# A change to a kernel

A Trainium2 kernel in raw Bass. Each change is traced through the code before it is run; then its result is given, and at the end why.

## The inputs

From the reference program:

~~~python
D_MODEL = 1024
BATCH = 1
SEQ = 256
DEPTH = 2
DEC_BATCH = 1
DEC_SEQ = 2048
PAST_LEN = 128
GRID_W = 64
HEAD_DIM = 64
EPS = 1e-6
NEG = -1e30
NA_HEADS = 8
NA_WIN_H = 8
NA_WIN_W = 16
WB_HEADS = 8
WB_KV_HEADS = 2
WB_WINDOW = 128
WB_BLOCK = 128
T5_BUCKETS = 32
T5_MAX_DIST = 128
MLA_HEADS = 16
MLA_Q_RANK = 256
MLA_KV_RANK = 128
MLA_NOPE = 64
MLA_ROPE = 32
MLA_V = 64
ROPE_THETA = 10000.0
MLA_QBLOCK = 128
NA_W = NA_HEADS * HEAD_DIM
WB_QW = WB_HEADS * HEAD_DIM
WB_KVW = WB_KV_HEADS * HEAD_DIM
EVEN_MIX = NA_W + WB_QW
EVEN_IN = 3 * NA_W + WB_QW + 2 * WB_KVW + EVEN_MIX
ODD_MIX = MLA_HEADS * MLA_V
ODD_IN = MLA_Q_RANK + MLA_KV_RANK + MLA_ROPE + ODD_MIX
N_EVEN = (DEPTH + 1) // 2
N_ODD = DEPTH // 2
kernel_name = "hybrid_natten_swa_mla_encoder"
_drawn_inputs = setup_inputs
def setup_inputs(seed: int = 0) -> dict:
    key = jax.random.key(seed)
    ks = jax.random.split(key, 21)
    D = D_MODEL
    def nrm(k, shape, s):
        return jax.random.normal(k, shape, jnp.float32) * s
    return {
        "x_prompt": nrm(ks[0], (BATCH, SEQ, D), 1.0),
        "x_sample": nrm(ks[1], (DEC_BATCH, DEC_SEQ, D), 1.0),
        "c_prompt": nrm(ks[2], (BATCH, D), 1.0),
        "c_sample": nrm(ks[3], (DEC_BATCH, D), 1.0),
        "ada_w": nrm(ks[4], (DEPTH, D, 3 * D), 0.5 * D ** -0.5),
        "ada_b": nrm(ks[5], (DEPTH, 3 * D), 0.02),
        "norm_g": 1.0 + nrm(ks[6], (DEPTH, D), 0.02),
        "t5_bias": nrm(ks[7], (T5_BUCKETS, WB_HEADS), 0.1),
        "ev_w_in": nrm(ks[8], (N_EVEN, D, EVEN_IN), D ** -0.5),
        "na_rpb": nrm(ks[9], (N_EVEN, NA_HEADS, 2 * NA_WIN_H - 1, 2 * NA_WIN_W - 1), 0.1),
        "wb_sink": nrm(ks[10], (N_EVEN, WB_HEADS), 0.5),
        "ev_w_out": nrm(ks[11], (N_EVEN, EVEN_MIX, D), EVEN_MIX ** -0.5),
        "mla_w_in": nrm(ks[12], (N_ODD, D, ODD_IN), D ** -0.5),
        "mla_q_norm": 1.0 + nrm(ks[13], (N_ODD, MLA_Q_RANK), 0.02),
        "mla_w_qb": nrm(ks[14], (N_ODD, MLA_Q_RANK, MLA_HEADS * (MLA_NOPE + MLA_ROPE)), MLA_Q_RANK ** -0.5),
        "mla_kv_norm": 1.0 + nrm(ks[15], (N_ODD, MLA_KV_RANK), 0.02),
        "mla_w_kvb": nrm(ks[16], (N_ODD, MLA_KV_RANK, MLA_HEADS * (MLA_NOPE + MLA_V)), MLA_KV_RANK ** -0.5),
        "mla_w_out": nrm(ks[17], (N_ODD, ODD_MIX, D), ODD_MIX ** -0.5),
        "final_g": 1.0 + nrm(ks[18], (D,), 0.02),
    }
def setup_inputs(seed=0):
    import zlib
    import numpy as np
    out = dict(_drawn_inputs(seed))
    spreads = {}
    factors = {'ada_b': 6.11,
     'norm_g': 8.0,
     't5_bias': 8.0,
     'na_rpb': 8.0,
     'wb_sink': 8.0,
     'mla_q_norm': 8.0,
     'mla_kv_norm': 8.0,
     'final_g': 2.9}
    for name, (base, spread) in spreads.items():
        noise = np.random.default_rng([zlib.crc32(name.encode()), seed]).standard_normal(out[name].shape)
        drawn = base * np.exp(spread * noise) if base else spread * noise
        out[name] = __import__('jax').numpy.asarray(drawn.astype(out[name].dtype))
    for name, factor in factors.items():
        out[name] = (out[name] * factor).astype(out[name].dtype)
    return out
~~~

## The kernel

This version passes the check below. Parts that the changes do not touch are left out, as marked.

~~~python
from contextlib import ExitStack
import numpy as np
import concourse.bass as bass
from concourse import mybir
FP32 = mybir.dt.float32
FP32R = mybir.dt.float32r
ALU = mybir.AluOpType
ACT = mybir.ActivationFunctionType
AX = mybir.AxisListType
P = 128
D = 1024
KT = D // P
SEQ_S, SEQ_P = 2048, 256
TOK = SEQ_S + SEQ_P
NT = TOK // P
NT_S = SEQ_S // P
CH = 512
# ... lines 18 to 21 left out
HD = 64
# ... lines 23 to 29 left out
RELS = 511
PAIRS = 8
Q_RANK, KV_RANK, ROPE = 256, 128, 32
MLA_K = 64 + ROPE
MLA_SCALE = float((64 + ROPE) ** -0.5)
QW = 1024
NKT = NT_S
# ... lines 37 to 85 left out
    for lo, hi in ((0, NT_S), (NT_S, NT)):
# ... lines 87 to 92 left out
def dram_ap(base, offset, pattern):
    return bass.AP(tensor=base.tensor, offset=offset, ap=pattern)
PIECES = 6
class Modulation:
    RING = 3
    def __init__(self, nc, a, m, ctx):
        sb = lambda n, s: ctx.enter_context(nc.sbuf_tensor(f"mod_{n}", s, FP32))
        sem = lambda n: ctx.enter_context(nc.semaphore(f"s_mod_{n}"))
# ... lines 101 to 104 left out
        self.w = sb("w", [P, self.RING, KT, CH])
        self.bias = sb("bias", [2, self.RING, CH])
        self.rows = sb("rows", [2, 2, CH])
        self.row_ps = [ctx.enter_context(nc.psum_tensor(f"mod_row{i}", [2, CH], FP32)) for i in range(2)]
        self.spread_ps = ctx.enter_context(nc.psum_tensor("mod_spread", [P, 2, CH], FP32))
# ... lines 110 to 115 stand in the diff
            sp.wait_ge(self.row_done, n - self.RING + 1)
            sp.wait_ge(self.row_read, n - self.RING + 1)
        sp.dma_start(self.w[:, slot], self.a["ada_w"][n]).then_inc(self.w_in[slot], 16)
        sp.dma_start(self.bias[:, slot], dram_ap(self.a["ada_b"], n * CH, [[0, 2], [1, CH]])).then_inc(self.w_in[slot], 16)
    def multiply(self, pe, n, ks):
        if ks[0] == 0:
            pe.wait_ge(self.w_in[n % self.RING], 32 * (n // self.RING + 1))
# ... lines 123 to 136 left out
    def spread(self, pe, n):
# ... lines 138 to 148 left out
    def keep_columns(self, dve, n):
# ... lines 150 to 152 left out
        at = slice(4 * (piece % 2), 4 * (piece % 2) + 4)
        src = self.spread_ps[:, 0, 0:8].rearrange("p (f b) -> p f b", b=2)
# ... lines 155 to 168 left out
def setup_stage(nc, a, m, mod):
    with ExitStack() as ctx:
        sb = lambda n, s: ctx.enter_context(nc.sbuf_tensor(n, s, FP32))
        sem = lambda n: ctx.enter_context(nc.semaphore(n))
        ps = lambda n, s: ctx.enter_context(nc.psum_tensor(n, s, FP32))
        c_cols = sb("c_cols", [P, KT, 2])
        ones = sb("ones_setup", [2, P])
        zeros = sb("zeros_setup", [P, 960])
        onehot = sb("onehot_sb", [32, RELS])
        t5 = sb("t5_sb", [32, 8])
        t5_rel = sb("t5_rel", [8, RELS])
        t5_ps = ps("t5_ps", [8, RELS])
        small_in = sem("s_small_in")
# ... lines 182 to 187 stand in the diff
        @block.sync
        def _(sp):
            sp.sem_inc(m.started, 1)
            for dst, src in smalls:
                sp.dma_start(dst[:], src).then_inc(small_in, 16)
# ... lines 193 to 200 left out
        def _(act):
# ... lines 202 to 212 left out
            src = t5_rel[:, :].rearrange("h (o r) -> h o r", o=1).broadcast_to([8, P, RELS])
# ... lines 214 to 246 left out
def norm_stage(nc, a, m, mod):
    SPAN = NT // PIECES
    KS = [range(0, 3), range(3, 6), range(6, KT)]
    with ExitStack() as ctx:
        sb = lambda n, s: ctx.enter_context(nc.sbuf_tensor(n, s, FP32))
        sem = lambda n: ctx.enter_context(nc.semaphore(n))
# ... lines 253 to 323 left out
def project_stage(nc, a, m, name, passes):
    RING = 3
    COLS = 512
    RUNS = [(p, c) for p in range(len(passes)) for c in range(NCH)]
    ITEMS = []
# ... lines 329 to 341 left out
    before = [sum(tiles[:n]) for n in range(len(RUNS) + 1)]
    stores = [16 * sum(tiles[i] for i in range(n, -1, -2)) for n in range(len(RUNS))]
    with ExitStack() as ctx:
        sb = lambda n, s, d=FP32: ctx.enter_context(nc.sbuf_tensor(f"{name}_{n}", s, d))
        sem = lambda n: ctx.enter_context(nc.semaphore(f"{name}_{n}"))
# ... lines 347 to 350 left out
        ps = [ctx.enter_context(nc.psum_tensor(f"{name}_ps{i}", [P, CH], FP32)) for i in range(8)]
        raw_in, hi_done, lo_done, step_done, result_done = sem("raw_in"), sem("hi"), sem("lo"), sem("step"), sem("result")
        stored = [sem(f"stored{i}") for i in range(2)]
        block = ctx.enter_context(nc.Block())
        def parts(i):
            kind, n, k = ITEMS[i]
# ... lines 357 to 359 left out
            c0, w = CHUNKS[RUNS[n][1]]
            slot = (n * KT + k) % RING
            return m.hT[:, k, c0:c0 + w], x_hi[:, slot, 0:w], x_lo[:, slot, 0:w]
        @block.sync
        def _(sp):
            def weights(p):
# ... lines 366 to 371 stand in the diff
                for f in range(tiles[n]):
                    sp.wait_ge(result_done, before[n] + f + 1)
                    dst = passes[p][4](f, c)
                    src = result[:, f, 0:width(n, f)]
                    if len(dst.shape) == 3:
                        src = src.rearrange("p (j d) -> p j d", d=dst.shape[-1])
                    sp.dma_start(dst, src).then_inc(stored[n % 2], 16)
# ... lines 379 to 405 left out
        def _(act):
            def evacuate(n):
                _, _, func, scale, _ = passes[RUNS[n][0]]
# ... lines 409 to 411 left out
                for f in range(tiles[n]):
                    nc.scalar.activation(result[:, f, 0:width(n, f)], ps[(before[n] + f) % 8][:, 0:width(n, f)], func,
                                         scale=scale).then_inc(result_done, 1)
            for i, (kind, n, k) in enumerate(ITEMS):
# ... lines 416 to 419 left out
                src, hi, _ = parts(i)
# ... lines 421 to 425 left out
        def _(dve):
            for i in range(len(ITEMS)):
                src, hi, lo = parts(i)
                dve.wait_ge(hi_done, i + 1)
                nc.vector.tensor_tensor(lo, src, hi.bitcast(FP32), ALU.subtract).then_inc(lo_done, 1)
def layer0_passes(a, m):
    columns = lambda dst: lambda f, c: dst[f, :, CHUNKS[c][0]:CHUNKS[c][0] + CHUNKS[c][1]]
    w = a["ev_w"]
    passes = []
    for i, (dst, func, scale) in enumerate(((m.na_q, ACT.Copy, HD ** -0.5), (m.na_k, ACT.Copy, 1.0), (m.na_g, ACT.Silu, 1.0),
                                            (m.wb_q, ACT.Copy, HD ** -0.5), (m.wb_g, ACT.Silu, 1.0))):
# ... lines 437 to 442 left out
def layer1_passes(a, m):
    columns = lambda p: lambda f, c: m.gateT[4 * p + f, :, CHUNKS[c][0]:CHUNKS[c][0] + CHUNKS[c][1]]
    return [(a["mla_w_gate"][p], 4 * P, ACT.Silu, 1.0, columns(p)) for p in range(2)]
def local_stage(nc, a, m, window):
    name = "wb" if window else "na"
    PB = 2
# ... lines 449 to 452 left out
    UNITS = [(h, *u) for h in range(2) for u in head_units]
# ... lines 454 to 458 left out
    with ExitStack() as ctx:
        sb = lambda n, s: ctx.enter_context(nc.sbuf_tensor(f"{name}_{n}", s, FP32))
        sem = lambda n: ctx.enter_context(nc.semaphore(f"{name}_{n}"))
# ... lines 462 to 485 left out
        out_ps = [ps(f"out{i}", [P, CH]) for i in range(2)]
        bias_in, qk_in, vg_in = [[sem(f"{n}{i}") for i in range(PB)] for n in ("bias_in", "qk_in", "vg_in")]
        table_done = sem("table")
        scores_done, biased_done, neg_done = sem("scores"), sem("biased"), sem("neg")
        exp_done, recip_done, probs_done = sem("exp"), sem("recip"), sem("probs")
        sum_done = sem("sum") if window else None
        transposed, probsT_done, pv_done = sem("transp"), sem("probsT"), sem("pv")
        mixed_done, stored = sem("mixed"), [sem(f"stored{i}") for i in range(PB)]
# ... lines 494 to 692 left out
        sb = lambda n, s, d=FP32: ctx.enter_context(nc.sbuf_tensor(f"{name}_{n}", s, d))
# ... lines 694 to 699 left out
        gated = sb("gated", [P, D])
# ... lines 701 to 705 left out
        out_ps = [ps(f"out{i}", [P, D]) for i in range(2)]
# ... lines 707 to 710 left out
        hi_done, lo_done = sem("hi"), sem("lo")
        out_done, gated_done, x_done = sem("out"), sem("gated"), sem("x")
        ss_done, rms_done, rstd_done, xn_done = sem("ss"), sem("rms"), sem("rstd"), sem("xn")
        xT_done, hT_done = (None, None) if final else (sem("xT"), sem("hT"))
        stored = [sem(f"stored{i}") for i in range(SR)]
# ... lines 716 to 848 left out
def latent_stage(nc, a, m):
    with ExitStack() as ctx:
        sb = lambda n, s, d=FP32: ctx.enter_context(nc.sbuf_tensor(f"lt_{n}", s, d))
# ... lines 852 to 857 left out
        ones = sb("ones", [P, P])
# ... lines 859 to 861 left out
        turn = sb("turn", [ROPE, 2, CH])
# ... lines 863 to 868 left out
        w_in, lat_in, ones_done = sem("w_in"), sem("lat_in"), sem("ones")
        lat_done, rope_done, raw_done, sq_done = sem("lat"), sem("rope"), sem("raw"), sem("sq")
        ss_done, rms_done, rstd_done, lat_out = sem("ss"), sem("rms"), sem("rstd"), sem("lat_out")
        turn_done = sem("turn")
# ... lines 873 to 888 left out
            def sums(c):
                n = CHUNKS[c][1]
                pe.wait_ge(sq_done, 3 * c + 3)
                if c >= 1:
                    pe.wait_ge(rms_done, 2 * c)
                nc.tensor.matmul(ss_ps[0][:, 0:n], ones[:], sq[:, 0, 0:n], start=True, stop=False)
                nc.tensor.matmul(ss_ps[0][:, 0:n], ones[:], sq[:, 1, 0:n], start=False, stop=True).then_inc(ss_done, 1)
                nc.tensor.matmul(ss_ps[1][:, 0:n], ones[:], sq[:, 2, 0:n], start=True, stop=True).then_inc(ss_done, 1)
# ... lines 897 to 929 left out
        def _(dve):
            nc.vector.memset(ones[:], 1.0).then_inc(ones_done, 1)
            dve.wait_ge(w_in, 48)
            for c, (c0, n) in enumerate(CHUNKS):
# ... lines 934 to 953 left out
                for f in range(3):
                    nc.vector.scalar_tensor_tensor(latT[f][:, c0:c0 + n], latT[f][:, c0:c0 + n], gain[:, f:f + 1],
                                                   rstd[:, f // 2, 0:n], ALU.mult, ALU.mult).then_inc(lat_out, 1)
def mla_stage(nc, a, m):
    ROW = MLA_K
    NU = 1 + 2 * NKT
    LAG = 2
    UNITS = [(0, 0)] + [(1 + x, k) for x in range(2) for k in range(NKT)]
    LAST = [0, NKT, 2 * NKT]
# ... lines 963 to 971 stand in the diff
    N_TASKS = len(TASKS)
    PROJ = 3 * NCH
    by_act = [1 if t[0] in "kqv" else 0 for t in TASKS]
    by_dve = [3 if t[0] == "q" else 1 for t in TASKS]
    act_to = np.cumsum(by_act).tolist()
    dve_to = np.cumsum(by_dve).tolist()
    A_ALL, D_ALL = act_to[-1], dve_to[-1]
    FIRST, LAST_STEP = 1 + (PROJ + 1) // 2, NU - 4
    POINT_TASKS = [[[] for _ in range(4)] for _ in range(NU + LAG)]
    for i in range(N_TASKS):
        if i < PROJ:
            at = 4 * (1 + i // 2) + 1 + 2 * (i % 2)
        elif i < N_TASKS - 1:
            at = 4 * FIRST + (i - PROJ) * 4 * (LAST_STEP + 1 - FIRST) // (N_TASKS - 1 - PROJ)
        else:
# ... lines 987 to 995 stand in the diff
        ps = lambda n, s: ctx.enter_context(nc.psum_tensor(f"ml_{n}", s, FP32))
        w_q = sb("w_q", [P, 2, P])
        w_k, w_v = sb("w_k", [P, HD]), sb("w_v", [P, HD])
        rope = sb("rope", [P, TOK])
        q_hi = [sb(f"q_hi{h}", [ROW + 1, TOK], FP32R) for h in range(2)]
# ... lines 1001 to 1042 stand in the diff
            for dst, src in ((w_k, "mla_w_k"), (w_q, "mla_w_q"), (w_v, "mla_w_v")):
                sp.dma_start(dst[:], a[src][0]).then_inc(w_in, 16)
            sp.dma_start(rope[HD:P], a["rope_q"]).then_inc(rope_in, 16)
            for h in range(2):
                sp.dma_start(k_hi[h][HD:MLA_K].bitcast(FP32), m.kr_dram[0]).then_inc(kr_in, 16)
                sp.dma_start(k_lo[h][HD:MLA_K].bitcast(FP32), m.kr_dram[1]).then_inc(kr_in, 16)
            def weights(H):
                sp.wait_ge(started, 1)
                sp.wait_ge(prep_mm, (H - 1) * N_TASKS + (PROJ + MM0))
                for dst, src in ((w_q, "mla_w_q"), (w_k, "mla_w_k"), (w_v, "mla_w_v")):
                    sp.dma_start(dst[:], a[src][H]).then_inc(w_in, 16)
            def rows(H, s):
                sp.wait_ge(rows_read, H + 1)
                sp.dma_start(q_hi[s][ROW:ROW + 1, 0:SEQ_S].bitcast(FP32), peak_rows[0:NT_S].bitcast(FP32))\
# ... lines 1057 to 1097 stand in the diff
                for done, value in last:
                    pool.wait_ge(done, value)
            def rotate_sum(H, c):
                turnover()
                n = CHUNKS[c][1]
                pool.wait_ge(rot_hi, H * NCH + (max(c - 1, 0) + HI0))
# ... lines 1104 to 1107 left out
            def rotate_lo(H, s, c):
                c0, n = CHUNKS[c]
# ... lines 1110 to 1115 left out
            def prepare(H, s):
                for kind, *c in TASKS[0:PROJ]:
                    if kind == "q":
                        rotate_sum(H, c[0])
                        rotate_lo(H, s, c[0])
            def gated(H, g):
                w = WIDTH[g]
# ... lines 1123 to 1143 stand in the diff
                                rotate_sum(H + 1, TASKS[i][1])
# ... lines 1145 to 1156 stand in the diff
            with pool.Fori(0, PAIRS - 1) as j:
                head(j, 1, True)
                head(j + 1, 0, True)
            head(PAIRS - 1, 1, False)
            gated(2 * PAIRS - 1, NG - 1)
        @block.tensor
        def _(pe):
            def mm(dst, lhsT, rhs, start, stop):
                return nc.tensor.matmul(dst, lhsT, rhs, start=start, stop=stop)
            def task(H, s, i):
                kind, *at = TASKS[i]
                dst = aux[(s + i) % 2]
                if i >= 2:
                    pe.wait_ge(prep_dve, H * D_ALL + (dve_to[i - 2] + DVE0))
                    if by_act[i - 2]:
                        pe.wait_ge(prep_act, H * A_ALL + act_to[i - 2])
                else:
                    pe.wait_ge(prep_dve, H * D_ALL + (i - 1 + DVE0))
                if i == FIRST_PEAK:
                    pe.wait_ge(prep_act, H * A_ALL + act_to[2 * NCH - 1])
                    pe.wait_ge(rot_hi, H * NCH + (NCH + HI0))
                if kind == "k":
                    c0, n = CHUNKS[at[0]]
                    last = mm(dst[0:HD, 0:n], w_k[:], m.kvlat[:, c0:c0 + n], True, True)
                elif kind == "q":
                    c0, n = CHUNKS[at[0]]
                    for r in range(2):
                        last = mm(dst[:, 0:n], w_q[:, r], m.qlat[:, r, c0:c0 + n], r == 0, r == 1)
                elif kind == "v":
                    c0, n = CHUNKS[at[0]]
                    for t in range(n // P):
                        last = mm(dst[:, t * HD:(t + 1) * HD], m.kvlat[:, c0 + t * P:c0 + (t + 1) * P], w_v[:], True, True)
                elif kind == "pp":
                    for t in range(2):
                        last = mm(dst[:, t * SEQ_P:(t + 1) * SEQ_P], q_hi[s][0:MLA_K, SEQ_S + t * P:SEQ_S + (t + 1) * P],
                                  k_hi[s][0:MLA_K, SEQ_S:TOK], True, True)
                elif kind == "s":
                    t, c = at
                    last = mm(dst[:], q_hi[s][0:MLA_K, t * P:(t + 1) * P], k_hi[s][0:MLA_K, c * CH:(c + 1) * CH],
                              True, True)
                else:
                    pe.wait_ge(neg_done, H * 2 + 2)
                    last = nc.tensor.transpose(dst[0:NT, 0:P], negpeak[:], m.ident[:])
                last.then_inc(prep_mm, 1)
            def score(H, s, n, half):
# ... lines 1202 to 1205 left out
                dst = scores[(s * NU + n) % 2]
                if half == 0:
                    pe.wait_ge(exp_done, H * (2 * NU) + (2 * (n - 1) + EXP0))
                if n == 0:
                    c, w, kt, q0 = half * SEQ_P, SEQ_P, NT_S + half, SEQ_S
                else:
                    c, w, kt = half * CH, CH, UNITS[n][1]
                    q0 = TOKEN0[UNITS[n][0]] + c
                keys, qs = slice(kt * P, (kt + 1) * P), slice(q0, q0 + w)
                mm(dst[:, c:c + w], k_hi[s][:, keys], q_hi[s][:, qs], True, False)
                mm(dst[:, c:c + w], k_hi[s][:, keys], q_lo[s][:, qs], False, False)
# ... lines 1217 to 1248 stand in the diff
                            task(H + 1, 1 - s, i)
            pe.sem_inc(prep_mm, MM0)
            pe.sem_inc(pv_done, PV0)
            pe.wait_ge(w_in, 48)
            for i in range(N_TASKS):
                if i == FIRST_PEAK:
# ... lines 1255 to 1270 stand in the diff
                    return
                c0, n = CHUNKS[at[0]]
# ... lines 1273 to 1279 stand in the diff
                    nc.scalar.activation(k_hi[s][0:HD, c0:c0 + n], src[0:HD, 0:n], ACT.Copy).then_inc(prep_act, 1)
                else:
                    nc.scalar.activation(q_hi[s][0:HD, c0:c0 + n], src[0:HD, 0:n], ACT.Copy, scale=MLA_SCALE)\
                      .then_inc(prep_act, 1)
            def rotated_hi(H, s, c):
                c0, n = CHUNKS[c]
# ... lines 1286 to 1288 left out
            def head(j, s, prepared):
                H = j * 2 + s
                for step in range(NU + LAG):
                    n = step
                    if n < NU:
                        w = CH if n == 0 else QW
# ... lines 1295 to 1302 stand in the diff
                            task(H + 1, 1 - s, i)
                        for i in STEP_TASKS[step - 1] if step else []:
                            if TASKS[i][0] == "q":
# ... lines 1306 to 1315 stand in the diff
                    rotated_hi(0, 0, TASKS[i][1])
            head(0, 0, True)
            with act.Fori(0, PAIRS - 1) as j:
                head(j, 1, True)
                head(j + 1, 0, True)
            head(PAIRS - 1, 1, False)
        @block.vector
# ... lines 1323 to 1329 stand in the diff
                src = aux[(s + i) % 2]
                dve.wait_ge(prep_mm, H * N_TASKS + (i + 1 + MM0))
                if kind in "kqv":
                    c0, n = CHUNKS[at[0]]
                if kind == "q":
                    dve.wait_ge(rot_done, H * NCH + (max(at[0] - 1, 0) + ROT0))
                    for i2, r in enumerate((HD, MLA_K)):
                        nc.vector.tensor_tensor(turn[HD:MLA_K, at[0] % 2, i2, 0:n], src[r:r + ROPE, 0:n],
                                                rope[r:r + ROPE, c0:c0 + n], ALU.mult).then_inc(turned, 1)
                    dve.wait_ge(turned, H * (2 * NCH) + (2 * at[0] + 2))
                    dve.sem_inc(prep_dve, 2)
                if kind in "kqv":
# ... lines 1342 to 1349 stand in the diff
                elif kind == "q":
                    nc.vector.scalar_tensor_tensor(q_lo[s][0:HD, c0:c0 + n], src[0:HD, 0:n], MLA_SCALE,
                                                   q_hi[s][0:HD, c0:c0 + n].bitcast(FP32), ALU.mult, ALU.subtract)\
                      .then_inc(prep_dve, 1)
                elif kind == "pp":
                    nc.vector.reduce_max(peaks[:, 4 * NT_S:4 * NT_S + 2], src[:].rearrange("p (t k) -> p t k", t=2), AX.X)\
                      .then_inc(prep_dve, 1)
                elif kind == "s":
                    col = 4 * at[0] + at[1]
                    nc.vector.reduce_max(peaks[:, col:col + 1], src[:], AX.X).then_inc(prep_dve, 1)
                    if i == N_TASKS - 2:
                        dve.wait_ge(prep_dve, H * D_ALL + (dve_to[i] + DVE0))
                        nc.vector.tensor_reduce(negpeak[:, 0:NT_S], peaks[:, 0:4 * NT_S].rearrange("p (t c) -> p t c", c=4),
                                                AX.X, ALU.max, negate=True).then_inc(neg_done, 1)
                        nc.vector.tensor_scalar(negpeak[:, NT_S:NT], peaks[:, 4 * NT_S:4 * NT_S + 2], -1.0, None, ALU.mult)\
                          .then_inc(neg_done, 1)
                else:
# ... lines 1367 to 1405 stand in the diff
            with dve.Fori(0, PAIRS - 1) as j:
# ... lines 1407 to 1414 stand in the diff
        dram = lambda n, s: nc.dram_tensor(n, s, FP32, kind="Internal").ap()
        sb = lambda n, s: ctx.enter_context(nc.sbuf_tensor(n, s, FP32))
        m.na_skew = dram("na_skew", (8 * NA_R * GRID_W, SKEW))
        m.wb_skew = dram("wb_skew", (8 * P, WB_PITCH))
# ... lines 1419 to 1422 left out
        m.mixT = dram("mixT", (PAIRS, P, TOK))
        m.gateT = dram("gateT", (PAIRS, P, TOK))
# ... lines 1425 to 1436 left out
        m.gate = [layer0.enter_context(nc.sbuf_tensor("gate0", [P, 2, D], FP32, side="right")), sb("gate1", [P, 2, D])]
        with ExitStack() as latents:
            with nc.sbuf_tensor("hT0", [P, KT, TOK], FP32) as hT:
# ... lines 1440 to 1449 left out
            with nc.sbuf_tensor("hT1", [P, KT, TOK], FP32) as hT:
# ... lines 1451 to 1472 left out
    two = lambda x: np.repeat(x[..., None], 2, -1)
# ... lines 1474 to 1509 left out
~~~

## The check

Each version is built for the chip and then run in the instruction-level simulator with its race detector on. The run must end, and the outputs must be finite and agree with the reference within bounds. A version can fail by a data race, a semaphore race, a deadlock, NaN or inf, wrong values, a read of memory that it has not written, or a refusal by the build. The simulator fills memory that was never written with NaN and refuses most reads of bytes that still belong to an earlier tile.

## Change 1, to the kernel above

~~~diff
--- before.py
+++ after.py
@@ -110,6 +110,7 @@
         self.w_in = [sem(f"w_in{i}") for i in range(self.RING)]
         self.row_done, self.row_read = sem("row"), sem("row_read")
         self.spread_done, self.piece_done = sem("spread"), sem("piece")
+        m.spent = [*self.w_in, self.row_done, self.row_read, self.spread_done, self.piece_done]
     def load(self, sp, n):
         slot, (l, piece) = n % self.RING, divmod(n, PIECES)
         if n >= self.RING:
@@ -182,6 +183,7 @@
         silu_done, pick_done, const_done = sem("s_silu"), sem("s_pick"), sem("s_const0")
         t5_mm, t5_evac, zeroed, skewed = sem("s_t5mm"), sem("s_t5ev"), sem("s_zeroed"), sem("s_skewed")
         block = ctx.enter_context(nc.Block())
+        m.spent += [small_in, silu_done, pick_done, const_done, t5_mm, t5_evac, zeroed, skewed]
         smalls = [(c_cols, a["c_cols"]), (mod.gain_cols, a["norm_gain_cols"]),
                   (m.ident, a["ident"]), (onehot, a["onehot"]), (t5, a["t5_bias"])]
         N_SMALL = len(smalls)
@@ -366,6 +368,9 @@
                 if p >= 1:
                     sp.wait_ge(lo_done, item_of["w", p - 1, KT - 1] + 1)
                 sp.dma_start(w_raw[:, :, 0:cols_of[p]], passes[p][0]).then_inc(raw_in, 16)
+            for done in m.spent:
+                sp.sem_clear(done)
+            m.spent.clear()
             weights(0)
             weights(1)
             for n, (p, c) in enumerate(RUNS):
@@ -963,9 +968,7 @@
     WIDTH = [SEQ_P, QW, QW]
     TOKEN0 = [SEQ_S, 0, QW]
     NG = len(WIDTH)
-    RC = 128
-    RECIPS = [w // RC for w in WIDTH]
-    RBEFORE = [sum(RECIPS[:g]) for g in range(NG + 1)]
+    SUMS = [w // P for w in WIDTH]
     TASKS = [t for c in range(NCH) for t in (("k", c), ("q", c))] + [("v", c) for c in range(NCH)] + [("pp",)]
     FIRST_PEAK = len(TASKS) - 1
     TASKS += [("s", t, c) for t in range(NT_S) for c in range(SEQ_S // CH)] + [("row",)]
@@ -987,9 +990,6 @@
             at = 4 * (LAST_STEP + 1) + 3
         POINT_TASKS[at // 4][at % 4].append(i)
     STEP_TASKS = [sum(points, []) for points in POINT_TASKS]
-    POOL_LO = [n % 2 == 1 for n in range(NU)]
-    pool_to = np.cumsum(POOL_LO).tolist()
-    vec_to = np.cumsum([not x for x in POOL_LO]).tolist()
     with ExitStack() as ctx:
         sb = lambda n, s, d=FP32: ctx.enter_context(nc.sbuf_tensor(f"ml_{n}", s, d))
         sem = lambda n: ctx.enter_context(nc.semaphore(f"ml_{n}"))
@@ -1001,42 +1001,45 @@
         q_lo = [sb(f"q_lo{h}", [ROW + 1, TOK], FP32R) for h in range(2)]
         k_hi = [sb(f"k_hi{h}", [ROW + 1, TOK], FP32R) for h in range(2)]
         k_lo = [sb(f"k_lo{h}", [ROW + 1, TOK], FP32R) for h in range(2)]
-        v_hi = sb("v_hi", [P, NT, 2, P], FP32R)
-        v_lo = sb("v_lo", [P, NT, 2, HD], FP32R)
-        turn = sb("turn", [MLA_K, 2, 2, CH])
-        rotated = sb("rotated", [MLA_K, 2, CH])
+        v_parts = sb("v_parts", [P, NT, 2, P], FP32R)
         peaks = sb("peaks", [P, 4 * NT_S + 2])
         negpeak = sb("negpeak", [P, NT])
         peak_rows = sb("peak_rows", [NT, P], FP32R)
         p_hi = sb("p_hi", [P, 3, QW], FP32R)
         p_lo = sb("p_lo", [P, 3, QW], FP32R)
-        p_f = sb("p_f", [P, 2, QW])
-        summed = [sb("summed_p", [P, SEQ_P]), sb("summed", [P, QW])]
-        out, gate = sb("out", [HD, QW]), sb("gate", [HD, QW])
+        p_f = sb("p_f", [P, 3, QW])
+        acc = [sb("acc_p", [P, SEQ_P]), sb("acc0", [P, QW]), sb("acc1", [P, QW])]
+        ones = sb("ones", [P, 1])
+        recip = sb("recip", [P, NG, QW // P])
+        spread = sb("spread", [HD, 2, QW])
+        weighed_turn, gate_rotated = sb("weighed_turn", [P, 2, QW]), sb("gate_rotated", [P, QW])
+        weighed = [sb("weighed_p", [HD, 2, SEQ_P])[:], weighed_turn[0:HD]]
+        turn = weighed_turn[:].rearrange("p a (b c) -> p a b c", c=CH)
+        gate, rotated = gate_rotated[0:HD], gate_rotated[:].rearrange("p (a c) -> p a c", c=CH)
         scores = [ps(f"scores{i}", [P, QW]) for i in range(2)]
         out_ps = ps("out_ps", [P, QW])
         aux = [ps(f"aux{i}", [P, CH]) for i in range(2)]
         names = ("w_in rope_in kr_in const prep_mm prep_act prep_dve turned rot rot_hi rot_lo neg rows "
-                 "scores exp lo_pool lo_vec pv copied recip out gated gate_in stored")
+                 "scores exp lo acc pv copied sums recip recip_out spread_in joined out gated gate_in stored")
         S = {n: sem(n) for n in names.split()}
         (w_in, rope_in, kr_in, const_done, prep_mm, prep_act, prep_dve, turned, rot_done, rot_hi, rot_lo, neg_done,
-         rows_read, scores_done, exp_done, lo_pool, lo_vec, pv_done, copied, recip_done, out_done, gated_done,
-         gate_in, stored) = S.values()
+         rows_read, scores_done, exp_done, lo_done, acc_done, pv_done, copied, sums_done, recip_done, recip_out,
+         spread_in, joined, out_done, gated_done, gate_in, stored) = S.values()
         started = m.started
         row_in = [sem(f"row_in{h}") for h in range(2)]
-        MM0, DVE0, ROT0, HI0, EXP0, PV0, OUT0, COPY0, GATED0, STORED0 = 1, 2, 1, 1, 4, 3, 3, 1, 1, 16
-        POOL0, VEC0 = pool_to[-1], vec_to[-1]
-        FINISH = [14, LAST[1] + LAG + 3, 2]
-        ORDER = [(FINISH[g], g) for g in (NG - 1, 0, 1)]
+        MM0, DVE0, ROT0, HI0, EXP0, PV0, COPY0, GATED0, STORED0 = 1, 2, 1, 1, 4, 3, 1, 1, 16
+        LO0, ACC0, SUM0, OUT0 = 3, 3, 3, 3
+        SUM_AT = [LAST[0] + LAG + 1, LAST[1] + LAG + 1, 0]
+        JOIN_AT = [SUM_AT[0] + 1, SUM_AT[1] + 1, 1]
+        SCALE_AT = [SUM_AT[0] + 8, SUM_AT[1] + 5, 4]
+        GATE_AT = [SCALE_AT[0] + 1, SCALE_AT[1] + 1, SCALE_AT[2] + 1]
+        rsum = nc.dram_tensor("ml_rsum", (NG, QW), FP32, kind="Internal").ap()
         block = ctx.enter_context(nc.Block())
-        osum = lambda g: summed[0 if g == 0 else 1]
-        def wait_lo(eng, H, n):
-            if n < 0:
-                H, n = H - 1, n + NU
-            if POOL_LO[n]:
-                eng.wait_ge(lo_pool, H * pool_to[-1] + (pool_to[n] + POOL0))
-            else:
-                eng.wait_ge(lo_vec, H * vec_to[-1] + (vec_to[n] + VEC0))
+        part = lambda g: weighed[0 if g == 0 else 1]
+        def turns(step, at):
+            for g in (NG - 1, 0, 1):
+                if at[g] == step:
+                    yield g
         @block.sync
         def _(sp):
             sp.sem_inc(stored, STORED0)
@@ -1057,41 +1060,63 @@
                   .then_inc(row_in[s], 16)
                 sp.dma_start(q_hi[s][ROW:ROW + 1, SEQ_S:TOK].bitcast(FP32), peak_rows[NT_S:NT].bitcast(FP32))\
                   .then_inc(row_in[s], 16)
-            def head(j, s, prepare):
+            def gate_load(H, j, s, g):
+                w, t0 = WIDTH[g], TOKEN0[g]
+                sp.wait_ge(started, 1)
+                sp.wait_ge(gated_done, H * NG + (g + GATED0))
+                sp.dma_start(gate[:, 0:w], m.gateT[j, s * HD:(s + 1) * HD, t0:t0 + w]).then_inc(gate_in, 16)
+            def spread_sum(H, s, g):
+                w = WIDTH[g]
+                sp.wait_ge(started, 1)
+                sp.wait_ge(recip_done, H * NG + (g + 1))
+                sp.dma_start(rsum[g, 0:w].rearrange("(p j) -> p j", j=SUMS[g]), recip[:, g, 0:SUMS[g]]).then_inc(recip_out, 16)
+                sp.wait_ge(recip_out, H * (16 * NG) + (16 * g + 16))
+                sp.dma_start(spread[:, (s + g) % 2, 0:w], dram_ap(rsum, g * QW, [[0, HD], [1, w]])).then_inc(spread_in, 16)
+            def store(H, j, s, g):
+                w, t0 = WIDTH[g], TOKEN0[g]
+                sp.wait_ge(started, 1)
+                sp.wait_ge(gated_done, H * NG + (g + 1 + GATED0))
+                sp.dma_start(m.mixT[j, s * HD:(s + 1) * HD, t0:t0 + w], part(g)[:, 0]).then_inc(stored, 16)
+            def head(j, s, prepare, first=False):
                 H = j * 2 + s
-                for g in range(NG):
-                    w, t0 = WIDTH[g], TOKEN0[g]
-                    sp.wait_ge(started, 1)
-                    sp.wait_ge(gated_done, H * NG + (g + GATED0))
-                    sp.dma_start(gate[:, 0:w], m.gateT[j, s * HD:(s + 1) * HD, t0:t0 + w]).then_inc(gate_in, 16)
-                    if g == 1 and prepare:
-                        rows(H + 1, 1 - s)
-                    sp.wait_ge(started, 1)
-                    sp.wait_ge(gated_done, H * NG + (g + 1 + GATED0))
-                    sp.dma_start(m.mixT[j, s * HD:(s + 1) * HD, t0:t0 + w], out[:, 0:w]).then_inc(stored, 16)
-                    if g == 0 and prepare == "all":
-                        weights(H + 2)
+                if not first:
+                    spread_sum(H - 1, 1 - s, NG - 1)
+                spread_sum(H, s, 0)
+                if not first:
+                    store(H - 1, (j if s else j - 1), 1 - s, NG - 1)
+                gate_load(H, j, s, 0)
+                store(H, j, s, 0)
+                gate_load(H, j, s, 1)
+                if prepare == "all":
+                    weights(H + 2)
+                spread_sum(H, s, 1)
+                store(H, j, s, 1)
+                gate_load(H, j, s, 2)
+                if prepare:
+                    rows(H + 1, 1 - s)
             weights(1)
             rows(0, 0)
-            head(0, 0, "all")
+            head(0, 0, "all", first=True)
             with sp.Fori(0, PAIRS - 2) as j:
                 head(j, 1, "all")
                 head(j + 1, 0, "all")
             head(PAIRS - 2, 1, "all")
             head(PAIRS - 1, 0, "last")
             head(PAIRS - 1, 1, None)
+            spread_sum(2 * PAIRS - 1, 1, NG - 1)
+            store(2 * PAIRS - 1, PAIRS - 1, 1, NG - 1)
             sp.wait_ge(stored, 16 * NG * 2 * PAIRS + STORED0)
         @block.gpsimd
         def _(pool):
             pool.sem_inc(gated_done, GATED0)
             pool.sem_inc(rot_done, ROT0)
-            pool.sem_inc(lo_pool, POOL0)
+            pool.sem_inc(lo_done, LO0)
             for h in range(2):
                 nc.gpsimd.memset(k_hi[h][ROW:ROW + 1, :].bitcast(FP32), 1.0).then_inc(const_done, 1)
                 nc.gpsimd.memset(k_lo[h][ROW:ROW + 1, :].bitcast(FP32), 0.0).then_inc(const_done, 1)
                 nc.gpsimd.memset(q_lo[h][ROW:ROW + 1, :].bitcast(FP32), 0.0).then_inc(const_done, 1)
             pool.wait_ge(const_done, 6)
-            nc.gpsimd.memset(v_hi[:, :, :, HD:P].bitcast(FP32), 1.0).then_inc(const_done, 1)
+            nc.gpsimd.memset(ones[:], 1.0).then_inc(const_done, 1)
             pool.wait_ge(const_done, 7)
             last = []
             def turnover():
@@ -1123,21 +1148,21 @@
                 turnover()
                 pool.wait_ge(gate_in, H * (16 * NG) + 16 * (g + 1))
                 pool.wait_ge(out_done, H * NG + (g + 1 + OUT0))
-                nc.gpsimd.tensor_tensor(out[:, 0:w], out[:, 0:w], gate[:, 0:w], ALU.mult).then_inc(gated_done, 1)
+                nc.gpsimd.tensor_tensor(part(g)[:, 0], part(g)[:, 0], gate[:, 0:w], ALU.mult).then_inc(gated_done, 1)
                 last[:] = [(gated_done, H * NG + (g + 1 + GATED0))]
             def head(j, s, prepared, first_head=False):
                 H = j * 2 + s
-                last[:] = [(lo_pool, H * pool_to[-1] + POOL0)]
+                last[:] = [(lo_done, H * NU + LO0)]
                 for step in range(NU + 1):
                     n = step - 1
-                    if n >= 0 and POOL_LO[n]:
+                    if n >= 0:
                         w = CH if n == 0 else QW
                         turnover()
                         pool.wait_ge(exp_done, H * (2 * NU) + (2 * n + 2 + EXP0))
                         pool.wait_ge(pv_done, H * NU + (n - 2 + PV0))
-                        nc.gpsimd.tensor_tensor(p_lo[:, n % 3, 0:w], p_f[:, (s * NU + n) % 2, 0:w],
-                                                p_hi[:, n % 3, 0:w].bitcast(FP32), ALU.subtract).then_inc(lo_pool, 1)
-                        last[:] = [(lo_pool, H * pool_to[-1] + (pool_to[n] + POOL0))]
+                        nc.gpsimd.tensor_tensor(p_lo[:, n % 3, 0:w], p_f[:, n % 3, 0:w],
+                                                p_hi[:, n % 3, 0:w].bitcast(FP32), ALU.subtract).then_inc(lo_done, 1)
+                        last[:] = [(lo_done, H * NU + (n + 1 + LO0))]
                     if prepared and step < NU:
                         for i in STEP_TASKS[step]:
                             if TASKS[i][0] == "q":
@@ -1145,12 +1170,11 @@
                         for i in STEP_TASKS[step - 1] if step else []:
                             if TASKS[i][0] == "q":
                                 rotate_lo(H + 1, 1 - s, TASKS[i][1])
-                    for first, g in ORDER:
-                        if step == first + RECIPS[g] + 2:
-                            if g < NG - 1:
-                                gated(H, g)
-                            elif not first_head:
-                                gated(H - 1, g)
+                    for g in turns(step, GATE_AT):
+                        if g < NG - 1:
+                            gated(H, g)
+                        elif not first_head:
+                            gated(H - 1, g)
             prepare(0, 0)
             turnover()
             head(0, 0, True, first_head=True)
@@ -1217,32 +1241,47 @@
                 last = mm(dst[:, c:c + w], k_lo[s][:, keys], q_hi[s][:, qs], False, True)
                 if half == 1:
                     last.then_inc(scores_done, 1)
-            def weigh(H, s, n, half):
+            def sums(H, g):
+                pe.wait_ge(copied, H * (2 * NG) + (2 * g + 2))
+                pe.wait_ge(acc_done, H * NU + (LAST[g] + 1 + ACC0))
+                columns = acc[g][:].rearrange("p (m j) -> p j m", j=SUMS[g])
+                for j in range(SUMS[g]):
+                    last = mm(out_ps[:, j:j + 1], columns[:, j], ones[:], True, True)
+                last.then_inc(sums_done, 1)
+            def weigh(H, s, n, half, first_head=False):
                 g, k = UNITS[n]
                 if half == 0:
-                    if n == 0 or k == 0:
-                        pe.wait_ge(copied, H * NG + (g + COPY0))
+                    if (n == 0 or k == 0) and not (first_head and n == 0):
+                        pe.wait_ge(recip_done, H * NG + g)
                     pe.wait_ge(exp_done, H * (2 * NU) + (2 * n + 2 + EXP0))
-                    wait_lo(pe, H, n)
+                    pe.wait_ge(lo_done, H * NU + (n + 1 + LO0))
                 if n == 0:
                     src, c, w, kt, first, last_k = half * SEQ_P, 0, SEQ_P, NT_S + half, half == 0, half == 1
                 else:
                     src, c, w, kt, first, last_k = half * CH, half * CH, CH, k, k == 0, k == NKT - 1
                 hi, lo = p_hi[:, n % 3, src:src + w], p_lo[:, n % 3, src:src + w]
-                mm(out_ps[:, c:c + w], v_hi[:, kt, s], hi, first, False)
-                mm(out_ps[0:HD, c:c + w], v_lo[:, kt, s], hi, False, False)
-                last = mm(out_ps[:, c:c + w], v_hi[:, kt, s], lo, False, last_k)
+                if first:
+                    mm(out_ps[:, c:c + w], v_parts[:, kt, s], hi, True, False)
+                last = mm(out_ps[0:HD, c:c + w], v_parts[:, kt, s, 0:HD], lo, False, False)
+                if not first:
+                    last = mm(out_ps[:, c:c + w], v_parts[:, kt, s], hi, False, last_k)
                 if half == 1:
                     last.then_inc(pv_done, 1)
-            def head(j, s, prepared):
+            def head(j, s, prepared, first_head=False):
                 H = j * 2 + s
                 pe.wait_ge(row_in[s], j * 32 + 32)
                 for step in range(NU + LAG):
                     for point in range(4):
                         if point < 2 and step < NU:
                             score(H, s, step, point)
+                        if point == 2:
+                            for g in turns(step, SUM_AT):
+                                if g < NG - 1:
+                                    sums(H, g)
+                                elif not first_head:
+                                    sums(H - 1, g)
                         if point >= 2 and step >= LAG:
-                            weigh(H, s, step - LAG, point - 2)
+                            weigh(H, s, step - LAG, point - 2, first_head)
                         for i in POINT_TASKS[step][point] if prepared else []:
                             if i == 0:
                                 pe.wait_ge(w_in, H * 48 + 96)
@@ -1255,16 +1294,16 @@
                     pe.wait_ge(kr_in, 64)
                 task(0, 0, i)
             pe.wait_ge(const_done, 7)
-            head(0, 0, True)
+            head(0, 0, True, first_head=True)
             with pe.Fori(0, PAIRS - 1) as j:
                 head(j, 1, True)
                 head(j + 1, 0, True)
             head(PAIRS - 1, 1, False)
+            sums(2 * PAIRS - 1, NG - 1)
         @block.scalar
         def _(act):
             act.sem_inc(exp_done, EXP0)
             act.sem_inc(rot_hi, HI0)
-            act.sem_inc(copied, COPY0)
             def task(H, s, i):
                 kind, *at = TASKS[i]
                 if not by_act[i]:
@@ -1273,7 +1312,7 @@
                 src = aux[(s + i) % 2]
                 act.wait_ge(prep_mm, H * N_TASKS + (i + 1 + MM0))
                 if kind == "v":
-                    nc.scalar.activation(v_hi[:, c0 // P:(c0 + n) // P, s, 0:HD],
+                    nc.scalar.activation(v_parts[:, c0 // P:(c0 + n) // P, s, 0:HD],
                                          src[:, 0:n // P * HD].rearrange("p (t d) -> p t d", d=HD), ACT.Copy)\
                       .then_inc(prep_act, 1)
                 elif kind == "k":
@@ -1295,8 +1334,8 @@
                         src = scores[(s * NU + n) % 2]
                         act.wait_ge(scores_done, H * NU + (n + 1))
                         act.wait_ge(pv_done, H * NU + (n - 2 + PV0))
-                        wait_lo(act, H, n - 2)
-                        nc.scalar.activation(p_f[:, (s * NU + n) % 2, 0:w], src[:, 0:w], ACT.Exp).then_inc(exp_done, 1)
+                        act.wait_ge(acc_done, H * NU + (n - 2 + ACC0))
+                        nc.scalar.activation(p_f[:, n % 3, 0:w], src[:, 0:w], ACT.Exp).then_inc(exp_done, 1)
                         nc.scalar.activation(p_hi[:, n % 3, 0:w], src[:, 0:w], ACT.Exp).then_inc(exp_done, 1)
                     if prepared:
                         for i in STEP_TASKS[step]:
@@ -1306,10 +1345,11 @@
                                 rotated_hi(H + 1, 1 - s, TASKS[i][1])
                     for g in range(NG):
                         if LAST[g] + LAG == step:
-                            act.wait_ge(out_done, H * NG + ((-2, 0, 2)[g] + OUT0))
+                            act.wait_ge(stored, H * (16 * NG) + (16 * (-1, 1, 2)[g] + STORED0))
                             act.wait_ge(pv_done, H * NU + (LAST[g] + 1 + PV0))
-                            nc.scalar.activation(osum(g)[:, 0:WIDTH[g]], out_ps[:, 0:WIDTH[g]], ACT.Copy)\
-                              .then_inc(copied, 1)
+                            for i in range(2):
+                                nc.scalar.activation(part(g)[:, i, 0:WIDTH[g]], out_ps[i * HD:(i + 1) * HD, 0:WIDTH[g]], ACT.Copy)\
+                                  .then_inc(copied, 1)
             for i in range(PROJ):
                 task(0, 0, i)
                 if TASKS[i][0] == "q":
@@ -1323,7 +1363,9 @@
         def _(dve):
             dve.sem_inc(prep_dve, DVE0)
             dve.sem_inc(out_done, OUT0)
-            dve.sem_inc(lo_vec, VEC0)
+            dve.sem_inc(acc_done, ACC0)
+            dve.sem_inc(sums_done, SUM0)
+            dve.sem_inc(joined, OUT0)
             dve.wait_ge(rope_in, 16)
             def task(H, s, i):
                 kind, *at = TASKS[i]
@@ -1342,8 +1384,8 @@
                     dve.wait_ge(prep_act, H * A_ALL + act_to[i])
                 if kind == "v":
                     dst = slice(c0 // P, (c0 + n) // P)
-                    nc.vector.tensor_tensor(v_lo[:, dst, s, 0:HD], src[:, 0:n // P * HD].rearrange("p (t d) -> p t d", d=HD),
-                                            v_hi[:, dst, s, 0:HD].bitcast(FP32), ALU.subtract).then_inc(prep_dve, 1)
+                    nc.vector.tensor_tensor(v_parts[:, dst, s, HD:P], src[:, 0:n // P * HD].rearrange("p (t d) -> p t d", d=HD),
+                                            v_parts[:, dst, s, 0:HD].bitcast(FP32), ALU.subtract).then_inc(prep_dve, 1)
                 elif kind == "k":
                     nc.vector.tensor_tensor(k_lo[s][0:HD, c0:c0 + n], src[0:HD, 0:n],
                                             k_hi[s][0:HD, c0:c0 + n].bitcast(FP32), ALU.subtract).then_inc(prep_dve, 1)
@@ -1367,39 +1409,58 @@
                     nc.vector.tensor_copy(peak_rows[:], src[0:NT, 0:P]).then_inc(prep_dve, 1)
                     dve.wait_ge(prep_dve, H * D_ALL + (D_ALL + DVE0))
                     dve.sem_inc(rows_read, 1)
-            def finish(H, g, i):
-                if i < RECIPS[g]:
-                    if i == 0:
-                        dve.wait_ge(copied, H * NG + (g + 1 + COPY0))
-                        dve.wait_ge(stored, H * (16 * NG) + (16 * g + STORED0))
-                    nc.vector.reciprocal(out[:, i * RC:(i + 1) * RC], osum(g)[HD:P, i * RC:(i + 1) * RC])\
-                      .then_inc(recip_done, 1)
-                elif i == RECIPS[g]:
-                    dve.wait_ge(recip_done, H * RBEFORE[-1] + RBEFORE[g + 1])
-                    nc.vector.tensor_tensor(out[:, 0:WIDTH[g]], osum(g)[0:HD, 0:WIDTH[g]], out[:, 0:WIDTH[g]], ALU.mult)\
-                      .then_inc(out_done, 1)
+            def gather(H, n):
+                g, k = UNITS[n]
+                src = p_f[:, n % 3]
+                dve.wait_ge(exp_done, H * (2 * NU) + (2 * n + 1 + EXP0))
+                if n == 0 or k == 0:
+                    dve.wait_ge(sums_done, H * NG + (g + 1 - NG + SUM0))
+                else:
+                    dve.wait_ge(acc_done, H * NU + (n + ACC0))
+                if n == 0:
+                    nc.vector.tensor_tensor(acc[g][:], src[:, 0:SEQ_P], src[:, SEQ_P:CH], ALU.add).then_inc(acc_done, 1)
+                elif k == 0:
+                    nc.vector.tensor_copy(acc[g][:], src).then_inc(acc_done, 1)
+                else:
+                    nc.vector.tensor_tensor(acc[g][:], acc[g][:], src, ALU.add).then_inc(acc_done, 1)
+            def invert(H, g):
+                dve.wait_ge(sums_done, H * NG + (g + 1 + SUM0))
+                dve.wait_ge(recip_out, H * (16 * NG) + (16 * g))
+                nc.vector.reciprocal(recip[:, g, 0:SUMS[g]], out_ps[:, 0:SUMS[g]]).then_inc(recip_done, 1)
+            def join(H, g):
+                w = WIDTH[g]
+                dve.wait_ge(copied, H * (2 * NG) + (2 * g + 2))
+                nc.vector.tensor_tensor(part(g)[:, 0], part(g)[:, 0], part(g)[:, 1], ALU.add).then_inc(joined, 1)
+            def scale(H, s, g):
+                w = WIDTH[g]
+                dve.wait_ge(joined, H * NG + (g + 1 + OUT0))
+                dve.wait_ge(spread_in, H * (16 * NG) + (16 * g + 16))
+                nc.vector.tensor_tensor(part(g)[:, 0], part(g)[:, 0], spread[:, (s + g) % 2, 0:w], ALU.mult).then_inc(out_done, 1)
             def head(j, s, prepared, first_head=False):
                 H = j * 2 + s
                 for step in range(NU + 1):
-                    ahead = len(POINT_TASKS[step][0])
-                    for i in STEP_TASKS[step][:ahead] if prepared else []:
-                        task(H + 1, 1 - s, i)
                     n = step - 1
-                    if n >= 0 and not POOL_LO[n]:
-                        dve.wait_ge(exp_done, H * (2 * NU) + (2 * n + 2 + EXP0))
-                        dve.wait_ge(pv_done, H * NU + (n - 2 + PV0))
-                        w = CH if n == 0 else QW
-                        nc.vector.tensor_tensor(p_lo[:, n % 3, 0:w], p_f[:, (s * NU + n) % 2, 0:w],
-                                                p_hi[:, n % 3, 0:w].bitcast(FP32), ALU.subtract).then_inc(lo_vec, 1)
-                    if prepared:
-                        for i in STEP_TASKS[step][ahead:]:
+                    for point in range(4):
+                        for i in POINT_TASKS[step][point] if prepared else []:
                             task(H + 1, 1 - s, i)
-                    for first, g in ORDER:
-                        if 0 <= step - first <= RECIPS[g]:
-                            if g < NG - 1:
-                                finish(H, g, step - first)
-                            elif not first_head:
-                                finish(H - 1, g, step - first)
+                        if point == 0 and n >= 0:
+                            gather(H, n)
+                        if point == 1:
+                            for g in turns(step, SUM_AT):
+                                if g < NG - 1:
+                                    invert(H, g)
+                                elif not first_head:
+                                    invert(H - 1, g)
+                    for g in turns(step, JOIN_AT):
+                        if g < NG - 1:
+                            join(H, g)
+                        elif not first_head:
+                            join(H - 1, g)
+                    for g in turns(step, SCALE_AT):
+                        if g < NG - 1:
+                            scale(H, s, g)
+                        elif not first_head:
+                            scale(H - 1, 1 - s, g)
             for i in range(N_TASKS):
                 task(0, 0, i)
             head(0, 0, True, first_head=True)
@@ -1407,8 +1468,9 @@
                 head(j, 1, True)
                 head(j + 1, 0, True)
             head(PAIRS - 1, 1, False)
-            for i in range(RECIPS[NG - 1] + 1):
-                finish(2 * PAIRS - 1, NG - 1, i)
+            invert(2 * PAIRS - 1, NG - 1)
+            join(2 * PAIRS - 1, NG - 1)
+            scale(2 * PAIRS - 1, 1, NG - 1)
 def build(nc, a):
     m = Mem()
     with ExitStack() as ctx:
~~~

### Trace

1. Hunks, in order.
 - `m.spent` collects seven names' worth of modulation semaphores (`w_in` is three) and eight setup semaphores. `project_stage` clears them on the sync queue before `weights(0)`.
 - `RC`, `RECIPS`, `RBEFORE` and `POOL_LO` go; `SUMS` = [2, 8, 8].
 - Buffers: `v_parts` replaces `v_hi`/`v_lo`; `p_f` has three slots; `acc`, `ones`, `recip`, `spread` and `weighed_p` are new. `turn` shares `weighed_turn`, and `rotated` shares `gate_rotated`.
 - Semaphores: `lo`, `acc`, `sums`, `recip_out`, `spread_in`, `joined`. DRAM: `rsum`.
 - Sync: `gate_load`, `spread_sum`, `store`. Pool: every `p_lo`, and the gate multiply on `part(g)`. PE: `sums`, a new `weigh`. Scalar: two copies per group. Vector: `gather`, `invert`, `join`, `scale`.

2. The clears: can a cleared semaphore still be waited on? The list is emptied after the first projection, so the second clears nothing. The stage calls, the end of a Block and the reuse of semaphore numbers are in left-out lines, so this stays undecided and carries no weight.

3. Space. Removed per partition: 18432+9216+8192+4096+8192+5120+8192 = 61440 bytes. Added: 18432+12288+9216+4+96+8192+8192+4096+2048 = 62564. Growth is about 1.1 KB. The whole total cannot be formed, since `Mem` and parts of the build are left out. PSUM is unchanged: 4+4+4+2+2 KiB = 16 KiB.

4. Aliases. `turn[HD:MLA_K, ...]` uses partitions 64 to 95 and `weighed_turn[0:HD]` uses 0 to 63, so they are disjoint. `gate` is partitions 0 to 63 likewise. The indices of `rotated` are in left-out lines.

5. `v_parts`: who writes columns 64 to 127 before PE reads them? Vector's "v" task writes `v_parts[:, dst, s, HD:P]`. PE waits `row_in[s]`, which follows `rows_read`, raised after all `prep_dve`. Closed.

6. `weigh`: in group 1, n=1 has k=0, so the first matmul starts all 128 rows and the low part then adds on rows 0 to 63. At k=15 the low part comes first and the full matmul stops. Halves 0 and 1 sit in different banks. For n=0 both halves use columns 0 to 255 and only half 0 starts. Rows 0-63 hold V_hi·hi + V_hi·lo and rows 64-127 hold V_lo·hi; `join` adds them. The arithmetic holds.

7. `sums`: `out_ps[m, j]` is the partition sum of `acc[p, m*J+j]`. `recip` is stored as "(p j)", so `rsum[g, m*J+j]` matches its query. Each column is its own start/stop group, and nothing accumulates across them. K is 128 and `ones` is covered by `const_done` 7.

8. `out_ps` reuse. `sums` runs at steps 3, 19 and 0 and waits `copied` >= 6H+2g+2, which is both copies. Vector's `invert` waits `sums_done` >= 3H+g+4 (SUM0=3). The next first `weigh` waits `recip_done` >= 3H+g: for n=0, 3H means group 2 of head H-1; for n=1, 3H+1. No bank is read and written together. Closed.

9. `p_f` with three slots, NU=33, so slots continue across heads. Scalar at n waits `acc_done` >= 33H+n+1, with ACC0=3: gathers through n-3. Pool's read of the same slot is covered because `pv_done` for n-3 follows PE's wait on `lo_done` for n-3. Closed.

10. `acc`: `gather` at the first tile waits `sums_done` >= 3H+g+1, meaning `sums(H-1, g)`. Later tiles wait the preceding `acc_done`, which covers Vector's own read-after-write. Closed.

11. `part(g)` and `stored`. Scalar waits 48H+16·(-1,1,2)+16. For g=0 the real count is 3H-1 stores, through (H-1,1). Store (H-1,2) is issued only after `spread_sum(H, 0)`, which needs this very copy, so it cannot supply the count. For g=1 the count is 3H+1, covering (H-1,2) and (H,0), all that can be out. For g=2 it is 3H+2. Exact each time.

12. Deadlock: sync in head H goes spread(H-1,2), spread(H,0), store(H-1,2), load(H,0), store(H,0), load(H,1), weights, spread(H,1), store(H,1), load(H,2), rows. Vector inverts at steps 0, 3, 19 and scales at 4, 11, 24; Pool gates at 5, 12, 25. Scalar's g=1 copy at step 18 needs store(H,0), gated at 12; its g=2 copy at 34 needs the one gated at 25. No cycle.

13. `recip_out`: `spread_sum` waits for 16·(3H+g+1) right after each first DMA, so one is in flight at a time. `rsum` is written then read behind that wait. Closed.

14. `spread` slots: (s+g)%2 alternates over successive groups. The slot for (H,0) was last read by the scale of (H-1,1), whose store sync waited on. (H,1) follows store(H-1,2), and (H,2) follows store(H,0). The bytes are safe from overwrite.

15. `spread_in`: can two of its DMAs be in flight? In head 1 sync runs `spread_sum(0, 0, 2)` and then `spread_sum(1, 1, 0)` with no wait on `spread_in` and no `store` between them. The second broadcast waits only for `recip_done` >= 4 and `recip_out` >= 64. `recip_done` 4 comes from `invert(1, 0)`, which waits `sums_done` 7 and `recip_out` >= 48. All of these concern PE sums and the small first DMAs, not the completion of the broadcast for (0,2).

16. The consumer: `scale(0, 1 - s, 2)` runs at Vector's step 4, after `invert(1, 0)` at step 3, and waits `spread_in` >= 0·48+32+16 = 48. The first two broadcasts gave 32. The remaining 16 may come from the broadcast of (0,2), or partly from that of (1,0), which may already be issued. The Trainium skill's page on DMA says two in-flight DMAs sharing a semaphore can satisfy the earlier wait before the earlier data has landed, and that completion is not FIFO per issuing engine.

17. Does a later line order them? `store(0, ...)` for group 2 stands after both `spread_sum` calls, so its `gated_done` wait comes too late. The other neighbours, (H,0) to (H,1) and (H,1) to (H,2), have a `store` between that follows `scale`. Only the pair (H-1,2), (H,0) is open, and it recurs at every head from 1. The read of `spread` is then not ordered behind its own write.

18. `gate_in`: each load waits for the preceding `gated_done`, which itself waited `gate_in`. One is in flight. Closed.

19. Weighing: operands, bank reuse and counts close, apart from `spread_in`, where one wait can be met by two broadcasts. In time the earlier broadcast probably finishes some steps sooner, so values would likely be right. A detector working on ordering should still object, most likely to the semaphore. The unsettled clears of step 2 point to the same class.

Verdict before the run: it fails with a semaphore race (chance of passing: 29 in 100).

### Result

The version passed the check. It also gave the right result on a Trainium2 chip.

## Why change 1 passed

A near version failed with a data race:

~~~text
RaceCondition: Serialization hazard (Pool instruction with Q7 core 0 writing SBUF partitions 96-111 then Pool instruction with Q7 core 6 writing SBUF partitions 96-111): the earlier instruction is Pool instruction #36 and engine Pool is only synchronized with Pool instructions through #30 when the current instruction issues; two Q7 cores both reading, or both writing, the same 16 SBUF partitions at the same time can corrupt data and hang the Pool engine (seen on trn2 hardware). Make the Pool engine wait for the earlier instruction's completion before it issues the current one.
Earlier instruction:
[cut]
~~~

From that version to this one:

~~~diff
--- before.py
+++ after.py
@@ -111,4 +111,5 @@
         self.row_done, self.row_read = sem("row"), sem("row_read")
         self.spread_done, self.piece_done = sem("spread"), sem("piece")
+        m.spent = [*self.w_in, self.row_done, self.row_read, self.spread_done, self.piece_done]
     def load(self, sp, n):
         slot, (l, piece) = n % self.RING, divmod(n, PIECES)
@@ -183,4 +184,5 @@
         t5_mm, t5_evac, zeroed, skewed = sem("s_t5mm"), sem("s_t5ev"), sem("s_zeroed"), sem("s_skewed")
         block = ctx.enter_context(nc.Block())
+        m.spent += [small_in, silu_done, pick_done, const_done, t5_mm, t5_evac, zeroed, skewed]
         smalls = [(c_cols, a["c_cols"]), (mod.gain_cols, a["norm_gain_cols"]),
                   (m.ident, a["ident"]), (onehot, a["onehot"]), (t5, a["t5_bias"])]
@@ -367,4 +369,7 @@
                     sp.wait_ge(lo_done, item_of["w", p - 1, KT - 1] + 1)
                 sp.dma_start(w_raw[:, :, 0:cols_of[p]], passes[p][0]).then_inc(raw_in, 16)
+            for done in m.spent:
+                sp.sem_clear(done)
+            m.spent.clear()
             weights(0)
             weights(1)
@@ -1111,4 +1116,5 @@
                 nc.gpsimd.memset(k_lo[h][ROW:ROW + 1, :].bitcast(FP32), 0.0).then_inc(const_done, 1)
                 nc.gpsimd.memset(q_lo[h][ROW:ROW + 1, :].bitcast(FP32), 0.0).then_inc(const_done, 1)
+            pool.wait_ge(const_done, 6)
             nc.gpsimd.memset(ones[:], 1.0).then_inc(const_done, 1)
             pool.wait_ge(const_done, 7)
~~~

The easiest place to break is Pool's short run of constants. `ROW` is 96, so each of the six memsets on `k_hi`, `k_lo` and `q_lo` starts at partition 96. There Q7 core 0, counted from the operand's start, serves partitions 96-111. `nc.gpsimd.memset(ones[:], 1.0)` starts at partition 0 and spans 128 partitions, so core 6 serves the same 96-111. Different bytes do not help: the message states the rule that two cores writing the same 16 partitions at once can corrupt data and hang Pool. The Trainium skill's GPSIMD page adds that consecutive Pool instructions are no barrier between cores.

`pool.wait_ge(const_done, 6)` closes it. Each of the six memsets adds 1, and the wait needs all six before `ones` is issued. The near version lacks exactly this wait and fails with core 0 against core 6 on 96-111. Its instruction #36 is likely the last `q_lo` memset and the current one likely the `ones` memset. The parent had the same wait in front of its `v_hi` memset.

The near version also lacks the semaphore clears, but its message says nothing about them. Whether they are needed alone was not run.

The trace in hindsight. No step visited Pool's constant block. Step 7 used "`ones` is covered by `const_done` 7", which settles only PE's later read, not the memset's Pool neighbours. Comparing start partitions 96 and 0 would have shown the risk and the wait that closes it.

Steps 15 to 17 led the forecast astray. Their counts are right: no wait on `spread_in` stands between the (H-1,2) and (H,0) broadcasts, and `scale(H-1, ..., 2)` waits 48H. But step 15 is wrong to set the `recip_out` wait aside. The small DMA of (H,0) is issued behind the (H-1,2) broadcast on the same queue, and the second broadcast is issued only after that small DMA's full 16. The Trainium skill's DMA page says that a completion increment lands only after every earlier write from its SDMA engine, and its rule for the engine count gives 16 engines to outer dims of 128 and of 64 alike. So that wait also stands behind the earlier broadcast's data, and the pair that steps 16 and 17 call open is ordered. Step 19 built its verdict on that pair; the checker accepted the version, and its reason is not shown.

Step 19 also counted the undecided clears of step 2 as evidence, although step 2 gave them no weight. Step 1's "seven names' worth" is five names and seven semaphores.

To carry over. When a Pool memset is replaced by one with another start partition, map the Q7 cores of it and of its unfinished Pool predecessors from each operand's start, and find the Pool wait on the predecessors' completion wherever different cores share 16 partitions.
